# A change to a kernel

A Trainium2 kernel in raw Bass. Each change is traced through the code before it is run; then its result is given, and at the end why.

## The inputs

From the reference program:

~~~python
D_MODEL = 2048
BATCH = 1
SEQ = 256
DEPTH = 1
SSM_WIDTH = D_MODEL // 2
SSM_GROUP = 16
SSM_GROUPS = SSM_WIDTH // SSM_GROUP
SSM_STATE = 64
ATTN_WIDTH = D_MODEL - SSM_WIDTH
HEAD_DIM = 128
N_HEADS = ATTN_WIDTH // HEAD_DIM
DILATED_BRANCHES = ((128, 1), (512, 4), (2048, 16))
FFN_HIDDEN = ((8 * D_MODEL + 3 * 256 - 1) // (3 * 256)) * 256
IN_PROJ_WIDTH = SSM_WIDTH + 3 * ATTN_WIDTH
N_MOD = 6
DT_MIN = 1e-3
DT_MAX = 1e-1
NORM_EPS = 1e-6
MASK_VALUE = -1e30
DEPTH_2 = 2
GRID_W = 64
CTX_LEN = 256
ROPE_THETA = 10000.0
Q_BLOCK = 128
LN_EPS = 1e-6
RMS_EPS = 1e-6
A_HEADS = 8
A_Q_LORA = 768
A_KV_LORA = 512
A_NOPE = 128
A_ROPE = 64
A_V = 128
A_SCALE = (A_NOPE + A_ROPE) ** -0.5
B_HEADS = 8
B_KV_HEADS = 2
B_GROUP = B_HEADS // B_KV_HEADS
B_HEAD_DIM = 128
B_SCALE = B_HEAD_DIM ** -0.5
A_WIDTH = A_HEADS * A_V
B_WIDTH = B_HEADS * B_HEAD_DIM
ATTN_WIDTH_2 = A_WIDTH + B_WIDTH
C_EXPAND = 2
C_WIDTH = C_EXPAND * D_MODEL
C_GROUPS = 16
N_EVEN = (DEPTH_2 + 1) // 2
def setup_inputs(seed=0):
    out = dict(first_inputs(seed))
    for name, value in second_inputs(seed + 1).items():
        if name != "x":
            out[name + "_2"] = value
    return out
def setup_inputs(seed=0):
    import zlib
    import numpy as np
    out = dict(_drawn_inputs(seed))
    spreads = {}
    factors = {'norm1_w': 8.0,
     'ssm_a_re': 64.0,
     'ssm_a_im': 64.0,
     'ssm_log_dt': 64.0,
     'ssm_b_re': 64.0,
     'ssm_b_im': 64.0,
     'ssm_c_re': 64.0,
     'ssm_c_im': 64.0,
     'q_norm_w': 8.0,
     'k_norm_w': 8.0,
     'norm2_w': 8.0,
     'ctx_2': 8.0,
     'c_ctx_2': 5.682,
     'ada_b_2': 8.0,
     'ln_b_2': 4.135,
     'w_in_attn_2': 3.416,
     'wq_b_2': 8.0,
     'q_lora_norm_2': 8.0,
     'kv_lora_norm_2': 8.0,
     'wkv_b_2': 5.081,
     'q_norm_b_2': 24.734,
     'k_norm_b_2': 26.119,
     'w_out_attn_2': 3.517}
    for name, (base, spread) in spreads.items():
        noise = np.random.default_rng([zlib.crc32(name.encode()), seed]).standard_normal(out[name].shape)
        drawn = base * np.exp(spread * noise) if base else spread * noise
        out[name] = __import__('jax').numpy.asarray(drawn.astype(out[name].dtype))
    for name, factor in factors.items():
        out[name] = (out[name] * factor).astype(out[name].dtype)
    return out
~~~

## The kernel

This version passes the check below. Parts that the changes do not touch are left out, as marked.

~~~python
from contextlib import ExitStack
import numpy as np
import concourse.bass as bass
from concourse import mybir
P = 128
D = 2048
S = 256
TT = S // P
KT = D // P
CW = 512
F32 = mybir.dt.float32
F32R = mybir.dt.float32r
# ... lines 13 to 35 left out
U_AIN = U_CTX + 3 * UPC
# ... lines 37 to 39 left out
COLS = {}
_o = 0
for _n, _w in (("c", 16), ("c2", 16), ("cctx", 16), ("n1", 16), ("n2", 16), ("bada", 96), ("bada2", 96), ("qn", 1),
               ("kn", 1), ("ssmd", 8), ("ql", 6), ("kvl", 4), ("are", 32), ("aim", 32), ("ldt", 32), ("slope", 8)):
    COLS[_n] = slice(_o, _o + _w)
    _o += _w
NCOLS = _o
def at(n, per=0, i=None):
    return n if i is None else i * per + n
class Chain:
# ... lines 50 to 54 left out
    def wait(self):
        if self.i is None:
# ... lines 57 to 65 left out
def program(nc, dram, out):
    ctx = ExitStack()
    sem_names = {}
    def sem(name):
        if name not in sem_names:
            sem_names[name] = ctx.enter_context(nc.semaphore(name))
        return sem_names[name]
    def sb(stack, name, shape, dt=F32):
        return stack.enter_context(nc.sbuf_tensor(name, shape, dt))
    raw = sb(ctx, "raw", [P, RING, 2, CW])
    a1 = ExitStack()
    start_slots = sb(a1, "start_slots", [P, 8, 2 * CW])
    a1.close()
    whi = sb(ctx, "whi", [P, SPLITS, 2, CW], F32R)
# ... lines 80 to 86 stand in the diff
    a1.close()
    hh = sb(ctx, "hh", [P, KT, S], F32R)
    hl = sb(ctx, "hl", [P, KT, S], F32R)
    x = sb(ctx, "x", [P, TT, D])
    xacc = sb(ctx, "xacc", [P, TT, D])
    ident = sb(ctx, "ident", [P, P])
    ones = sb(ctx, "ones", [P, P])
    cols = sb(ctx, "cols", [P, NCOLS])
    cond = sb(ctx, "cond", [P, 48])
    modc = sb(ctx, "modc", [P, 192])
    modx = sb(ctx, "modx", [P, 32])
    mscalex = sb(ctx, "mscalex", [P, KT])
    mscale = sb(ctx, "mscale", [P, KT])
    stat = sb(ctx, "stat", [P, TT, 4, 6])
    mv = sb(ctx, "mv", [P, TT, 2])
    rstd = sb(ctx, "rstd", [P, TT, 1])
    ms = sb(ctx, "ms", [P, TT, 1])
    mhalf = sb(ctx, "mhalf", [P, 32])
    psum = ctx.enter_context(nc.psum_tensor("psum", [P, 8, CW], F32))
    h32 = sb(ctx, "h32", [P, 2, 2, S])
    aim2 = sb(ctx, "aim2", [P, 2, 2, PAIRS])
    msq = sb(ctx, "msq", [P, TT, 16])
    rqk = sb(ctx, "rqk", [P, TT, 16])
    neg = sb(ctx, "neg", [P, TT])
    den = sb(ctx, "den", [P, TT])
    rden = sb(ctx, "rden", [P, 2, TT])
    qcol = sb(ctx, "qcol", [P, 1])
    d4 = sb(ctx, "skip_columns", [P, PAIRS])
# ... lines 115 to 123 left out
    s_acc, s_red, s_mod = sem("ada_ops"), sem("ada_reduced"), sem("mod_ready")
    s_slot = [sem(f"ada_slot_landed{j}") for j in range(8)]
    s_zc, s_aused, s_condz, s_sel = sem("cond_windows_zero"), sem("ada_round_used"), sem("cond_windows_ready"), sem("select_ready")
    s_arow, s_atr, s_mcol = sem("ada_row"), sem("ada_row_turned"), sem("ada_columns")
    arow = h32[:].rearrange("p a b c -> p (a b c)")[:, 0:CW]
    block = ctx.enter_context(nc.Block())
    def w_rows(w, kt, kn):
        return w.rearrange("(k p) n -> p k n", p=P)[:, kt:kt + kn]
    def load(sp, u, src, w=CW, per=0, i=None):
        kn = src.shape[1]
        if i is not None or u >= RING:
            sp.wait_ge(s_lo, at(u - RING + 1, per, i))
        sp.dma_start(raw[:, u % RING, 0:kn, 0:w], src).then_inc(s_raw[u % RING], 16)
    def high(act, u, w=CW, kn=2, per=0, i=None):
        act.wait_ge(s_raw[u % RING], 16 * (u // RING + 1) + (16 if u >= U_AIN + UPC else 0))
        if i is not None or u >= SPLITS:
            act.wait_ge(s_mm, at(u - SPLITS + 1, per, i))
        nc.scalar.copy(whi[:, u % SPLITS, 0:kn, 0:w], raw[:, u % RING, 0:kn, 0:w]).then_inc(s_hi, 1)
    def low(dve, u, w=CW, kn=2, per=0, i=None):
        dve.wait_ge(s_hi, at(u + 1, per, i))
        if i is not None or u >= SPLITS:
# ... lines 145 to 147 left out
    def multiply(pe, u, tiles, kt, last_kt, w=CW, kn=2, per=0, i=None, first_kt=0):
        pe.wait_ge(s_lo, at(u + 1, per, i))
        for k in range(kn):
            for ah, al, t, bank in tiles:
                o = psum[:, bank, 0:w]
                a = slice(t * P, t * P + P)
# ... lines 154 to 168 left out
    def lat(b0):
        return [(hh, hl, t, b0 + t) for t in range(TT)]
    PE_PAIRS = (0, 1, 2, 3, 4, 5, 6, 7, 8, 9, 12, 13, 14)
    PE_SETS = ((0, 4, 1), (4, 2, 1), (6, 4, 1), (10, 3, 2))
# ... lines 173 to 205 left out
    def rounds_pe(pe, r0, r1):
        for r in range(r0, r1):
            n = r // 8
            st = next(k for k, (p0, np_, v) in enumerate(PE_SETS) if p0 <= n < p0 + np_)
            p0, np_, vectors = PE_SETS[st]
            if r == 8 * p0:
                if st == 0:
                    pe.wait_ge(s_condz, 4)
                elif SET_BANKS[st][0] == SET_BANKS[st - 1][1]:
                    pe.wait_ge(s_mcol, st)
                else:
                    pe.wait_ge(s_arow, st)
            pi = n - p0
            for e in range(2):
                _, landed, count = slot(2 * r + e)
                pe.wait_ge(landed, count)
            for half in range(2):
                for e in range(2):
                    kt, g = (2 * r + e) % 16, 2 * half + e
# ... lines 225 to 236 stand in the diff
    def set_turn_pe(pe, st):
        pe.wait_ge(s_arow, st + 1)
# ... lines 239 to 246 stand in the diff
                ins = nc.tensor.matmul(o[:, 4 * half + j], arow[:, j * P:(j + 1) * P], sel[:, half, 0:n],
                                       start=True, stop=True)
        ins.then_inc(s_atr, 1)
    def set_store_dve(dve, st):
        p0, np_, vectors = PE_SETS[st]
        c0, n = 8 * PE_PAIRS[p0], 8 * np_
# ... lines 253 to 259 stand in the diff
    def ada_src(q):
        if q < 24:
            w, c = dram["w_ada"][0], q
        elif q < 36:
            w, c = dram["ada_w_2"][0], q - 24
        else:
# ... lines 266 to 276 left out
    acc = powers[:].rearrange("p a b -> p (a b)")
    def ada_sum(dve, q, kt):
        g = pair_rank(q)
        if kt == 0 and g:
            dve.wait_ge(s_red, g)
        dve.wait_ge(s_slot[kt % 4], 16 * (SLOT_USES[1] + 4 * g + kt // 4 + 1))
        c0 = 0 if q < 24 else 16
        w, s = arawf[:, 1024 * (kt % 4):1024 * (kt % 4) + 1024], cond[:, c0 + kt:c0 + kt + 1]
        if kt == 0:
            ins = nc.vector.tensor_scalar(acc, w, s, None, ALU.mult)
        else:
# ... lines 288 to 298 stand in the diff
    def ada_store(dve, q):
        dve.wait_ge(s_red, pair_rank(q) + 1)
        bias = cols[:, COLS["bada"].start + 4 * q:COLS["bada"].start + 4 * q + 8]
        nc.vector.tensor_tensor(modc[:, 4 * q:4 * q + 8], psum[:, 6, 0:8], bias, ALU.add).then_inc(s_mod, 1)
    s_dual, s_dred = sem("two_vector_ops"), sem("two_vector_reduced")
    def dual_load(sp, kt):
# ... lines 305 to 307 left out
    def dual_sum(dve, kt):
# ... lines 309 to 312 left out
        for v in range(2):
            s = cond[:, 16 + 16 * v + kt:17 + 16 * v + kt]
            if kt == 0:
                ins = nc.vector.tensor_scalar(acc2[:, v], w, s, None, ALU.mult)
            else:
                ins = nc.vector.scalar_tensor_tensor(out=acc2[:, v], in0=w, scalar=s, in1=acc2[:, v],
                                                     op0=ALU.mult, op1=ALU.add)
# ... lines 320 to 336 stand in the diff
        for t in range(TT):
            for c in range(4):
                ch(nc.vector.bn_stats(stat[:, t, c], src[:, t, c * CW:(c + 1) * CW]))
        norm_rest_dve(dve, ch, k, src, xn, rms)
    def norm_rest_dve(dve, ch, k, src, xn, rms, beside=None):
        ch.wait()
# ... lines 343 to 356 left out
        for cs in (slice(0, CW), slice(CW, D)):
            for t in range(TT):
                if rms:
                    ins = nc.vector.tensor_scalar(xn[:, t, cs], src[:, t, cs], rstd[:, t], None, ALU.mult)
                else:
                    ins = nc.vector.tensor_scalar(xn[:, t, cs], src[:, t, cs], mv[:, t, 0:1], rstd[:, t],
# ... lines 363 to 367 left out
    def turn_pe(pe, k, xn, kn, r0=0, r1=8, banks=(4, 5)):
        pe.wait_ge(s_xn, 2 * kn + 1)
        for r in range(r0, r1):
# ... lines 371 to 374 left out
            for j in range(2):
                for t in range(TT):
                    kt = 2 * r + j
                    ins = nc.tensor.transpose(psum[:, banks[r % 2], j * S + t * P:j * S + t * P + P],
                                              xn[:, t, kt * P:(kt + 1) * P], ident[:])
# ... lines 380 to 401 left out
    def gate_dve(dve, k, col0, diag, r0=0, r1=4):
        for r in range(r0, r1):
# ... lines 404 to 406 left out
            for j in range(4):
                c = col0 + 4 * r + j
                ins = nc.vector.tensor_scalar(diag[:, r % 2, j * P:(j + 1) * P], ident[:], modc[:, c:c + 1], None,
                                              ALU.mult)
            ins.then_inc(s_diag, 1)
    def gate_pe(pe, k, diag, bank=6, r0=0, r1=4):
        for r in range(r0, r1):
# ... lines 414 to 417 left out
            nc.tensor.matmul(psum[:, bank], ones[:], diag[:, r % 2], start=True, stop=True).then_inc(s_grow, 1)
    def gate_act(act, k, row, bank=6, r0=0, r1=4):
        for r in range(r0, r1):
            act.wait_ge(s_grow, 4 * k + r + 1)
            nc.scalar.copy(row[:, r * CW:(r + 1) * CW], psum[:, bank]).then_inc(s_growc, 1)
# ... lines 423 to 465 left out
    s_mh, s_ones = sem("minus_half"), sem("ones")
    TWO_PI = 2.0 * np.pi
# ... lines 468 to 471 left out
    PI_IN = float(np.nextafter(np.float32(np.pi), np.float32(0)))
    def ssm_params_dve(dve, ch):
# ... lines 474 to 477 left out
        are, aim = cols[:, COLS["are"]], cols[:, COLS["aim"]]
        dt, lg, th, mag, kk, r, r2, cs, sn, nr, dn, zr, zi, t0, t1 = small[:15]
# ... lines 480 to 493 left out
        V.tensor_scalar(r2, r2, -1.0, float(np.pi / 2), ALU.mult, ALU.add).then_inc(s_arg, 1)
        dve.wait_ge(s_fun, 4)
        ar, ai = apow[:, 0, :, 0], apow[:, 1, :, 0]
        tt(ar, mag, cs, ALU.mult)
# ... lines 498 to 520 left out
        def double(pw, n):
            br, bi = (pw[:, q, :, n - 1:n].broadcast_to([P, PAIRS, n]) for q in range(2))
            pr, pi = pw[:, 0, :, 0:n], pw[:, 1, :, 0:n]
# ... lines 524 to 526 left out
            tt(tb, pi, bi, ALU.mult)
            tt(pw[:, 0, :, n:2 * n], ta, tb, ALU.subtract)
            tt(ta, pr, bi, ALU.mult)
            tt(tb, pi, br, ALU.mult)
# ... lines 531 to 542 left out
    def windows_dve(dve, ch):
        V = nc.vector
        for h in range(2):
            gs = slice(16 * h, 16 * h + 16)
# ... lines 547 to 556 left out
    def reads_dve(dve, ch):
# ... lines 558 to 560 left out
        for b in range(2):
            g = slice(16 * b, 16 * b + 16)
# ... lines 563 to 574 left out
    def ssm_params_act(act):
        act.wait_ge(s_const, 16)
        nc.scalar.activation(small[0], cols[:, COLS["ldt"]], ACT.Exp).then_inc(s_fun, 1)
# ... lines 578 to 596 left out
    def window_turn_pe(pe, g0, g1):
        pe.wait_ge(s_W, 1 + g0 // 8)
        for g in range(g0, g1):
            if g >= 4:
                pe.wait_ge(s_bt4, g - 3)
            for j in range(4):
                ins = nc.tensor.transpose(psum[:, g % 4, j * P:(j + 1) * P], W[:, j % 2, 2 * g + j // 2]
                                          .rearrange("p i c -> p (i c)"), ident[:])
# ... lines 605 to 627 left out
    def skip_act(act):
        for i in range(4):
            for pp in range(4):
                ins = nc.scalar.copy(d4[32 * i:32 * i + 32, pp::4], cols[32 * pp:32 * pp + 32, COLS["ssmd"]])
# ... lines 632 to 634 left out
    def u_turn_pe(pe, b):
# ... lines 636 to 640 left out
        for f in range(4):
            for t in range(TT):
                ft = 4 * b + f
                ins = nc.tensor.transpose(psum[:, 4 + f // 2, (f % 2) * S + t * P:(f % 2) * S + t * P + P],
                                          proj[:, t, ft * P:(ft + 1) * P], ident[:])
# ... lines 646 to 673 left out
    def scan(pool, ch, b):
        h = hs[:, b]
        hv = h.rearrange("p r g (c j) -> p r g c j", j=8)
        g = slice(16 * b, 16 * b + 16)
# ... lines 678 to 701 left out
        for ro, pi, ei, op in ((0, 0, 0, ALU.add), (0, 1, 1, ALU.subtract), (1, 0, 1, ALU.add), (1, 1, 0, ALU.add)):
            pw = pw4[:, pi, g, 0:7].unsqueeze(2).broadcast_to([P, 16, 7, 7])
# ... lines 704 to 706 left out
            if (ro, pi) == (1, 1):
# ... lines 708 to 747 left out
    def a1_square_act(act, qq, half):
        act.wait_ge(s_inev, 3 * half + qq + 3)
        if qq + 2 * half:
            act.wait_ge(s_sqr, qq + 2 * half)
        for t in range(TT):
            for h in range(4 * half, 4 * half + 4):
# ... lines 754 to 757 left out
    def a1_mean_dve(dve, half):
        dve.wait_ge(s_sqr, 2 * half + 2)
        v = msq[:].rearrange("p t (q h) -> p t q h", q=2)[:, :, :, 4 * half:4 * half + 4]
        nc.vector.tensor_scalar(v, v, 1.0 / HD, RMS_EPS, ALU.mult, ALU.add).then_inc(s_ms, 1)
    def a1_norms_pool(pool, half):
        pool.wait_ge(s_ms, half + 1)
        e = mhalf[:].rearrange("p (t q h) -> p t q h", t=TT, q=2)[:, :, :, 0:4]
        v, r = (a[:].rearrange("p t (q h) -> p t q h", q=2)[:, :, :, 4 * half:4 * half + 4] for a in (msq, rqk))
# ... lines 766 to 778 left out
    def a1_turn_pe(pe, h, i=None):
# ... lines 780 to 782 left out
        if i is not None or h >= 1:
            pe.wait_ge(s_qkT, at(h, 1, i))
        for qq in range(2):
            for t in range(TT):
                ins = nc.tensor.transpose(psum[:, 2, qq * S + t * P:qq * S + t * P + P], staged[:, t, qq], ident[:])
        ins.then_inc(s_qkt, 1)
    def a1_qkT_act(act, h, i=None):
        act.wait_ge(s_qc, 1)
        act.wait_ge(s_qkt, at(h + 1, 1, i))
        if i is not None or h >= 1:
            act.wait_ge(s_sc, at(h, 1, i))
        nc.scalar.activation(qkT[:, 0], psum[:, 2, 0:S], ACT.Copy, scale=qcol[:, 0:1])
        nc.scalar.activation(qkT[:, 1], psum[:, 2, S:2 * S], ACT.Copy, scale=cols[:, COLS["kn"]]).then_inc(s_qkT, 1)
    def a1_scores_pe(pe, h, i=None):
        pe.wait_ge(s_qkT, at(h + 1, 1, i))
        if i is not None or h >= 1:
# ... lines 799 to 803 left out
    def a1_max_dve(dve, ch, h, i=None):
        dve.wait_ge(s_sc, at(h + 1, 1, i))
        if i is not None or h >= 1:
            dve.wait_ge(s_pt, at(h, 1, i))
        sl = cols[:, bass.ds(at(COLS["slope"].start + h, 1, i), 1)]
# ... lines 809 to 814 left out
    def a1_exp_act(act, h, i=None):
        act.wait_ge(s_mx, at(h + 1, 1, i))
        for t in range(TT):
            ins = nc.scalar.activation(prob[:, t], prob[:, t], ACT.Exp, bias=neg[:, t:t + 1])
# ... lines 819 to 826 left out
    def a1_pturn_pe(pe, h, i=None):
# ... lines 828 to 830 left out
        if i is not None or h >= 1:
            pe.wait_ge(s_pT, at(h, 1, i))
        for kt in range(2):
            for t in range(TT):
                ins = nc.tensor.transpose(psum[:, 0, kt * S + t * P:kt * S + t * P + P],
                                          prob[:, t, kt * P:(kt + 1) * P], ident[:])
# ... lines 837 to 942 left out
    def pairs_dve(dve, u0, steps, evac=None, ch=None, ch_per=0, before_last=None):
        def step(i, first=False):
            for j in range(2 * UPC):
# ... lines 946 to 950 left out
                if i is None and j in (g, g + 1):
# ... lines 952 to 960 left out
    def pairs_pe(pe, u0, steps, s_ev, b0=0, beside=None):
        def step(i, first=False, beside=None):
            for j in range(2 * UPC):
# ... lines 964 to 966 left out
                multiply(pe, u0 + j, lat(b0 + 2 * c), 2 * (j % UPC), KT - 1, per=2 * UPC, i=i)
# ... lines 968 to 1189 left out
    def in_dve(dve, ch):
        for n in range(44):
            if n < 8:
                turn_dve(dve, 0, h32, mscale, modc[:, 0:16], n, n + 1)
# ... lines 1194 to 1258 left out
        dve.wait_ge(s_mcol, 2)
# ... lines 1260 to 1301 left out
    def gated(dve, ch, c, per, i, u0, dst, src, scale, s_ev, row, mixed_tmp, b0=0):
# ... lines 1303 to 1306 left out
        b = b0 + 2 * (c % 2)
        cs = bass.ds(at(c * CW, per * CW, i), CW)
        ch(nc.vector.tensor_tensor(mixed_tmp, psum[:, b:b + 2], row[:, cs].unsqueeze(1).broadcast_to([P, TT, CW]), ALU.mult))
        ch.wait()
        nc.vector.scalar_tensor_tensor(out=dst[:, :, cs], in0=src[:, :, cs], scalar=scale, in1=mixed_tmp,
                                       op0=ALU.mult, op1=ALU.add).then_inc(s_ev, 1)
        dve.wait_ge(s_ev, at(c + 1, per, i))
        for t in range(TT):
            ch(nc.vector.bn_stats(stat[:, t, at(c, per, i)], dst[:, t, cs]))
# ... lines 1316 to 1334 left out
    class Hidden:
        def __init__(self, name, u0, wg, wu, wd, gcol, ucol, steps, fourier):
            self.u0, self.wg, self.wu, self.wd, self.gcol, self.ucol = u0, wg, wu, wd, gcol, ucol
            self.steps, self.fourier = steps, fourier
# ... lines 1339 to 1347 left out
    def hidden_sp(sp, H, c, q=None, perq=0, lo=0):
        n = 24 if not isinstance(c, int) or c > 0 else 16
        before = (c - 1) * CW if isinstance(c, int) else sp.snap((c - 1) * CW)
        for j in range(n):
# ... lines 1352 to 1354 left out
            else:
                jj = j - 16
                rows = H.wd.rearrange("(k p) n -> k p n", p=P)[bass.ds(4 * (c - 1) + 2 * (jj % 2), 2)]
                src = rows.rearrange("k p n -> p k n")[:, :, (jj // 2) * CW:(jj // 2 + 1) * CW]
            load(sp, src=src, **H.unit(c, j))
            if not H.fourier and c == 0 and j == 15:
                sp.wait_ge(s_oev, 4)
            if H.fourier and c == 0 and j == 15:
                tables_sp(sp)
            if not H.fourier and c == 9 and j == 0:
                sp.wait_ge(s_acc, 16 * 8)
                sp.dma_start(actx, dram["ctx_2"][0].rearrange("(t p) n -> p t n", p=P)).then_inc(s_ctx, 16)
            if q is not None and j in ADA24:
                for kt in range(2 * ADA24.index(j), 2 * ADA24.index(j) + 2):
                    ada_load(sp, q, kt)
            if not H.fourier and 1 <= c <= 8:
# ... lines 1371 to 1415 left out
    def hidden_act(act, H, c):
        first = isinstance(c, int) and c == 0
        if first:
            turn_act(act, 4 if H.fourier else 1, h32, hh, 0, 4)
            high(act, **H.unit(c, 4))
        for j in range(4 if first else 0, 16 if first else 24):
            if not first:
                for r in range(2):
                    if j == PARTS_AT[H.fourier][r]:
                        hidden_high_act(act, H, c, r)
# ... lines 1426 to 1432 stand in the diff
                    gate_act(act, 1, row2, 7, r, r + 1)
            if not H.fourier and c == 10 and j in range(6, 21, 2):
                turn_act(act, 2, h32, ch_h, j // 2 - 3, j // 2 - 2)
            if H.fourier and c == 6 and j in (14, 16, 20, 22):
                r = (14, 16, 20, 22).index(j)
                gate_act(act, 3, row2, 7, r, r + 1)
            if H.fourier and j == 23:
# ... lines 1440 to 1442 left out
            if first and 5 <= j < 9:
                turn_act(act, 4 if H.fourier else 1, h32, hh, j - 1, j)
        if H.fourier and first:
# ... lines 1446 to 1452 left out
    def hidden_up_dve(dve, H, c):
        dve.wait_ge(s_mm, H.used(c, 15))
        later = not isinstance(c, int) or c >= 1
        if H.fourier:
# ... lines 1457 to 1487 left out
    def first_turn_dve(dve, H, r0, r1):
        if H.fourier:
            turn_dve(dve, 4, h32, mscale, modc[:, 144:160], r0, r1)
        else:
            turn_dve(dve, 1, h32, mscale, modc[:, 48:64], r0, r1)
    def hidden_dve(dve, H, c, q=None, perq=0, lo=0):
        first, second = (isinstance(c, int) and c == v for v in (0, 1))
        n = 16 if first else 24
        if first:
            first_turn_dve(dve, H, 0, 3)
            if H.fourier:
                low(dve, H.u0 + 3)
            first_turn_dve(dve, H, 3, 4)
        for j in range(4 if first else 0, n):
            if not first:
                for r in range(2):
                    if j == PARTS_AT[H.fourier][r]:
                        hidden_low_dve(dve, H, c, r)
                if second and j == 3 and not H.fourier:
                    hidden_up_dve(dve, H, 0)
                if not second and j in (1, 3):
                    hidden_add_dve(dve, H, c - 1, 2 + j // 2)
                if H.fourier and j == 7:
                    hidden_product_dve(dve, H, c - 1)
# ... lines 1512 to 1521 stand in the diff
                    if j in (18, 19):
                        ctx_stats_dve(dve, chd[0], j - 18)
                    if j == 21:
                        ctx_norm_dve(dve, chd[0])
                if H.fourier and c == 6:
                    if j == 10:
# ... lines 1528 to 1530 left out
                if not H.fourier and c == 10 and j in range(4, 19, 2):
                    turn_dve(dve, 2, h32, mscalex, modx[:, 0:16], j // 2 - 2, j // 2 - 1, (7, 7))
                if second and j == 21:
                    dve.wait_ge(s_zero, 3 if H.fourier else 1)
# ... lines 1535 to 1537 left out
            if first and j < 8:
                first_turn_dve(dve, H, j, j + 1)
            if q is not None and j in ADA24:
                for kt in range(2 * ADA24.index(j), 2 * ADA24.index(j) + 2):
                    ada_sum(dve, q, kt)
            if not H.fourier and not first and c <= 8 and j in (18, 20):
# ... lines 1544 to 1550 stand in the diff
        for n in (2, 3):
            hidden_add_dve(dve, H, c - 1, n)
        hidden_product_dve(dve, H, c - 1)
        for r in range(2):
            hidden_low_dve(dve, H, c, r)
        for jj in range(8):
# ... lines 1557 to 1561 left out
    def hidden_tail_dve(dve, ch, H, n):
        cs = slice(n * CW, (n + 1) * CW)
        o = xacc[:, :, cs]
# ... lines 1565 to 1570 left out
        ch(nc.vector.tensor_tensor(o, o, row2[:, cs].unsqueeze(1).broadcast_to([P, TT, CW]), ALU.mult))
        ch.wait()
        ch(nc.vector.scalar_tensor_tensor(out=x[:, :, cs], in0=x[:, :, cs], scalar=ALPHA, in1=o, op0=ALU.mult, op1=ALU.add))
        ch.wait()
        for t in range(TT):
            ch(nc.vector.bn_stats(stat[:, t, n], x[:, t, cs]))
    def last_norm_dve(dve, ch):
# ... lines 1578 to 1587 left out
        for t in range(TT):
            for b in range(2):
                cs = slice(1024 * b, 1024 * b + 1024)
                nc.vector.scalar_tensor_tensor(out=x[:, t, cs], in0=x[:, t, cs], scalar=rstd[:, t], in1=lnb[:, cs],
                                               op0=ALU.mult, op1=ALU.add).then_inc(s_post, 1)
    def hidden_dft1_pe(pe, H, c):
# ... lines 1594 to 1596 left out
        for t in range(TT):
            for g in range(2):
                for half in range(2):
                    ins = nc.tensor.matmul(psum[:, 2 + t, g * S:(g + 1) * S],
                                           ub[:, g, half * S + t * P:half * S + t * P + P], dft[:, half],
                                           start=(half == 0), stop=(half == 1))
        ins.then_inc(H.f1, 1)
    def hidden_dft2_pe(pe, H, c):
# ... lines 1605 to 1607 left out
        for g in range(2):
            for half in range(2):
                o = psum[:, 2 + g, half * S:(half + 1) * S]
                for t in range(TT):
                    nc.tensor.matmul(o[:, 0:129], dfts[:, 2 * g + t, half * P:half * P + P], dft[:, t, 0:129],
                                     start=(t == 0), stop=(t == TT - 1))
                for t in range(TT):
                    ins = nc.tensor.matmul(o[:, 129:256], dfts[:, 2 * g + t, S + half * P:S + half * P + P], dft2[:, t, 1:128],
# ... lines 1616 to 1631 left out
    def hidden_pe(pe, H, c, q=None, perq=0, lo=0):
        first = isinstance(c, int) and c == 0
        later = not isinstance(c, int) or c >= 2
        k, kn = (4, 5) if H.fourier else (1, 1)
        if first:
            turn_pe(pe, k, xn, kn, 0, 4)
        for j in range(16 if first else 24):
# ... lines 1639 to 1652 left out
            if not first:
                if H.fourier and j == 3:
                    hidden_dft2_pe(pe, H, c - 1)
                if H.fourier and j == 19:
                    hidden_dft1_pe(pe, H, c)
            if not H.fourier and 1 <= c <= 8 and j in (5, 11, 17):
# ... lines 1659 to 1667 stand in the diff
            if H.fourier and c == 6 and j in (11, 13, 17, 19):
                r = (11, 13, 17, 19).index(j)
                gate_pe(pe, 3, diag, 7, r, r + 1)
            if not H.fourier and c == 10 and j in range(2, 17, 2):
# ... lines 1672 to 1677 stand in the diff
        c = H.steps
        if H.fourier:
            hidden_dft2_pe(pe, H, c - 1)
        for jj in range(8):
            hidden_down_pe(pe, H, c, jj, {"u": H.u0 + 24 * c - 8 + jj})
    ffn = Hidden("ffn", U_FFN, dram["w_ffn_gate"][0], dram["w_ffn_up"][0], dram["w_ffn_down"][0], 0, 0, FFN_CH, False)
    fou = Hidden("fourier", U_FOU, dram["w_in_fourier_2"][0], dram["w_in_fourier_2"][0], dram["w_out_fourier_2"][0],
# ... lines 1685 to 1692 left out
    acc2 = lng[:].rearrange("p (v n) -> p v n", v=2)
# ... lines 1694 to 1752 left out
    def ctx_norm_dve(dve, ch):
        ch(nc.vector.tensor_scalar(mscalex[:], modx[:, 16:32], 1.0, None, ALU.add))
# ... lines 1755 to 1804 left out
    def tail_dve(dve, ch, n):
        cs = slice(n * CW, (n + 1) * CW)
        o = xacc[:, :, cs]
# ... lines 1808 to 1810 left out
        nc.vector.tensor_tensor(o, o, row2[:, cs].unsqueeze(1).broadcast_to([P, TT, CW]), ALU.mult).then_inc(ffn.dv, 1)
        dve.wait_ge(ffn.dv, 4 * FFN_CH - 3 + n)
        ch(nc.vector.tensor_tensor(x[:, :, cs], x[:, :, cs], o, ALU.add))
        ch.wait()
        for t in range(TT):
            ch(nc.vector.bn_stats(stat[:, t, n], x[:, t, cs]))
    def ctx_dve(dve, ch):
# ... lines 1818 to 1822 left out
        for k in range(-8, 3 * UPC):
# ... lines 1824 to 1827 left out
            if k == 4:
                ch(nc.vector.tensor_scalar(mscale[:], modc[:, 112:128], 1.0, None, ALU.add))
                norm_rest_dve(dve, ch, 3, x, xn, False)
            if 11 <= k < 19:
                turn_dve(dve, 3, h32, mscale, modc[:, 96:112], k - 11, k - 10)
            low(dve, U_CTX + k, CTX[k // UPC][1] if k >= 0 else CW)
    AIN = ((0, 512, 0), (512, 320, 2), (768, 512, 4), (2368, 512, 0), (1344, 512, 2), (1856, 512, 4))
    def ain_sp(sp):
        w = dram["w_in_attn_2"][0]
        for a in range(6 * UPC):
            c, wd, b = AIN[a // UPC]
            u, rows = U_AIN + a, w_rows(w, 2 * (a % UPC), 2)
            if a // UPC == 1:
                load(sp, u, rows[:, :, c:c + S], S)
                sp.dma_start(raw[:, u % RING, :, S:S + ROPE], rows[:, :, 1280:1344]).then_inc(s_raw[u % RING], 16)
            else:
                load(sp, u, rows[:, :, c:c + wd], wd)
# ... lines 1845 to 1874 left out
    def z_stats_dve(dve, ch, g):
# ... lines 1876 to 1890 left out
        k = slice(0, 2) if g == 0 else slice(2, 6)
# ... lines 1892 to 1898 left out
    def z_mean_dve(dve, g):
        dve.wait_ge(s_sq, (1, 3)[g])
        k = slice(22, 30) if g == 0 else slice(6, 22)
# ... lines 1902 to 1937 left out
    def rope(ch, v, heads, n, table, tmp, done=None):
        V = nc.vector
        t = tmp[:, 0:heads * n].rearrange("p (h e) -> p h e", h=heads)
        cs = table[:, 0:n].unsqueeze(1).broadcast_to([P, heads, n])
# ... lines 1942 to 1946 left out
        ch(V.tensor_tensor(v, v, cs, ALU.mult))
        ch.wait()
        ins = V.tensor_tensor(v, v, t, ALU.add)
        ch(ins)
        ch.wait()
        if done is not None:
# ... lines 1953 to 1978 left out
    def z_pool(pool, g):
        k = (slice(0, 2), slice(2, 6), slice(22, 30), slice(6, 22))[g]
        pool.wait_ge(s_m2, g + 1)
        nc.gpsimd.tensor_tensor(r6[:, k], ms6[:, k], mhalf[:, 0:k.stop - k.start], ALU.pow).then_inc(s_r2, 1)
    def z_turn_pe(pe, r):
# ... lines 1984 to 1990 left out
        for j in range(4):
# ... lines 1992 to 1995 left out
            ins = nc.tensor.transpose(psum[:, 6 + r % 2, j * P:(j + 1) * P], src, ident[:])
        ins.then_inc(s_zt, 1)
    def z_turn_act(act, r):
        act.wait_ge(s_zt, r + 1)
        if r < 3:
            for j in range(2):
                c = COLS["ql"].start + 2 * r + j
                ins = nc.scalar.activation(cqTh[:, 2 * r + j], psum[:, 6 + r % 2, j * S:(j + 1) * S], ACT.Copy,
                                           scale=cols[:, c:c + 1])
        else:
            c = COLS["kvl"].start + r - 3
            ins = nc.scalar.activation(ckvTh[:, r - 3], psum[:, 6 + r % 2], ACT.Copy, scale=cols[:, c:c + 1])
        ins.then_inc(s_zh, 1)
    def z_turn_dve(dve, r):
        dve.wait_ge(s_zh, r + 1)
        for j in range(2 if r < 3 else 1):
            if r < 3:
                c, i0, o, h = (COLS["ql"].start + 2 * r + j, psum[:, 6 + r % 2, j * S:(j + 1) * S],
                               cqTl[:, 2 * r + j], cqTh[:, 2 * r + j])
            else:
                c, i0, o, h = COLS["kvl"].start + r - 3, psum[:, 6 + r % 2], ckvTl[:, r - 3], ckvTh[:, r - 3]
            ins = nc.vector.scalar_tensor_tensor(out=o, in0=i0, scalar=cols[:, c:c + 1], in1=h.bitcast(F32),
                                                 op0=ALU.mult, op1=ALU.subtract)
        ins.then_inc(s_zl, 1)
    def k_turn_pe(pe, r):
# ... lines 2021 to 2025 left out
        for j in range(2 if r == 0 else 4):
            if r == 0:
                ins = nc.tensor.transpose(psum[0:64, 6, j * P:(j + 1) * P], kpe[:, j], ident[:])
            else:
                ins = nc.tensor.transpose(psum[:, 8 - r, j * P:(j + 1) * P], kvb[:, j, (r - 1) * HD:r * HD], ident[:])
# ... lines 2031 to 2091 left out
    def head_turn_pe(pe, i, k):
# ... lines 2093 to 2100 left out
        for t in range(TT):
            if k < 2:
                nc.tensor.transpose(psum[:, 0, t * P:(t + 1) * P], qp[:, t, 192 * k:192 * k + 128], ident[:])
                ins = nc.tensor.transpose(psum[0:64, 0, S + t * P:S + (t + 1) * P], qp[:, t, 192 * k + 128:192 * k + 192],
                                          ident[:])
            else:
                h = head(i, k)
                ins = nc.tensor.transpose(psum[:, 0, t * P:(t + 1) * P], qb[:, t, h * HD:(h + 1) * HD], ident[:])
        if k < 2:
            for t in range(4):
                ins = nc.tensor.transpose(psum[:, 1, t * P:(t + 1) * P], kvp[:, t, 256 * k:256 * k + 128], ident[:])
        ins.then_inc(s_ta, 1)
    def head_scores_pe(pe, i, k):
# ... lines 2114 to 2117 left out
        for t in range(TT):
            a = slice(t * P, t * P + P)
# ... lines 2120 to 2125 left out
    def head_pturn_pe(pe, i, k):
# ... lines 2127 to 2131 left out
        for kt in range(4):
            for t in range(TT):
                o = (kt % 2) * S + t * P
                ins = nc.tensor.transpose(psum[:, 4 + kt // 2, o:o + P], prob2[:, t, kt * P:(kt + 1) * P], ident[:])
# ... lines 2136 to 2140 left out
        for kt in range(4):
# ... lines 2142 to 2186 left out
        ins = nc.scalar.copy(qT2[:, 0], psum[:, 0, 0:S])
# ... lines 2188 to 2191 left out
    def head_exp_act(act, i, k):
# ... lines 2193 to 2196 left out
        for t in range(TT):
            nc.scalar.activation(prob2[:, t], psum[:, 2 + t], ACT.Exp, bias=neg[:, t:t + 1],
# ... lines 2199 to 2275 left out
    def gate_mult_dve(dve, half):
        dve.wait_ge(s_ge, 2 * half + 2)
        dve.wait_ge(s_y2, 8 * half + 8)
        for b, y in enumerate((yA, qb)):
            v = y[:, :, CW * half:CW * half + CW]
# ... lines 2281 to 2372 left out
    def mid_norm_dve(dve, ch):
# ... lines 2374 to 2389 left out
        nc.vector.tensor_copy(neg[:, 0:1], cols[:, 0:1]).then_inc(s_xn, 2)
    def post_norm_dve(dve, ch, k, gain, bias):
# ... lines 2392 to 2396 left out
        for t in range(TT):
            ins = nc.vector.tensor_tensor(x[:, t], x[:, t], bias, ALU.add)
# ... lines 2399 to 2402 left out
    def rest_sp(sp):
# ... lines 2404 to 2417 left out
        pairs_sp(sp, U_AOUT + 2 * UPC, dram["w_out_attn_2"][0], 1, c0=2 * CW, order=KORD)
        fourier_steps(sp, lambda c, q, per, lo: hidden_sp(sp, fou, c, q, per, lo))
        hidden_end_sp(sp, fou)
        for t in range(TT):
            for b in range(2):
                sp.wait_ge(s_post, 3 + 2 * t + b)
                cs = slice(1024 * b, 1024 * b + 1024)
                sp.dma_start(out[0, t * P:(t + 1) * P, cs], x[:, t, cs]).then_inc(s_out, 16)
# ... lines 2426 to 2449 left out
    def rest_dve(dve, ch):
# ... lines 2451 to 2454 left out
        ch(nc.vector.tensor_scalar(mscale[:], modc[:, 160:176], 1.0, None, ALU.add))
# ... lines 2456 to 2473 left out
    def _(sp):
        sp.dma_start(cols[:], dram["cols"]).then_inc(s_const, 16)
        sp.dma_start(ident[:], dram["ident"]).then_inc(s_one, 16)
# ... lines 2477 to 2483 left out
        ffn_steps(sp, lambda c, q, per, lo: hidden_sp(sp, ffn, c, q, per, lo))
        hidden_end_sp(sp, ffn)
        rest_sp(sp)
    @block.gpsimd
    def _(pool):
# ... lines 2489 to 2494 stand in the diff
        nc.gpsimd.memset(kt4[:], 0.0).then_inc(s_ktz, 1)
        norm_pool(pool, 0)
        turn_pool(pool, 0, h32, hh, hl)
        scan(pool, ch, 0)
        a1_norms_pool(pool, 0)
# ... lines 2500 to 2507 left out
    def _(act):
        act.wait_ge(s_const, 16)
        nc.scalar.activation(cond[:], cols[:, 0:48], ACT.Silu).then_inc(s_sil, 1)
        act.wait_ge(s_zc, 1)
        for v, c in enumerate(("c", "c2")):
            nc.scalar.activation(condz[:, v, :, 3], cols[:, COLS[c]], ACT.Silu).then_inc(s_condz, 1)
        nc.scalar.activation(condz[:, 1, :, 7], cols[:, COLS["cctx"]], ACT.Silu).then_inc(s_condz, 2)
# ... lines 2515 to 2531 left out
    def _(dve):
        ch = Chain(dve, s_chd)
        chd.append(ch)
        dve.wait_ge(s_const, 16)
        dve.wait_ge(s_one, 16)
# ... lines 2537 to 2544 stand in the diff
        nc.vector.tensor_scalar(qcol[:], cols[:, COLS["qn"]], HD ** -0.5, None, ALU.mult).then_inc(s_qc, 1)
        windows_dve(dve, ch)
        norm_dve(dve, ch, 0, x, xn, True)
        reads_dve(dve, ch)
        set_store_dve(dve, 0)
        dve.wait_ge(s_mcol, 1)
        ch(nc.vector.scalar_tensor_tensor(out=mscale[:], in0=modc[:, 16:32], scalar=1.0, in1=cols[:, COLS["n1"]],
# ... lines 2552 to 2554 left out
        def before_ffn():
            set_store_dve(dve, 2)
            dve.wait_ge(s_mcol, 3)
            ch(nc.vector.scalar_tensor_tensor(out=mscale[:], in0=modc[:, 64:80], scalar=1.0, in1=cols[:, COLS["n2"]],
# ... lines 2559 to 2592 left out
    ctx.close()
# ... lines 2594 to 2596 left out
def shape_tables():
# ... lines 2598 to 2601 left out
    ang = 2 * np.pi * (np.outer(np.arange(S), np.arange(S)) % S) / S
    dft = np.concatenate([np.cos(ang), np.sin(ang)], 1) / 16
    out = {
        "dist": np.where(n > 0, d, 1e33).astype(np.float32), "count": n.astype(np.float32),
        "ident": np.eye(P, dtype=np.float32),
# ... lines 2607 to 2609 left out
    for name, rot in (("rope_a", 64), ("rope_b", 128)):
# ... lines 2611 to 2613 left out
        cs, sn = np.cos(a).astype(np.float32), np.sin(a).astype(np.float32)
        out[name] = np.concatenate([np.repeat(cs, 2, 1), np.stack([-sn, sn], 2).reshape(S, rot)], 1)
    return out
def kernel(**inputs):
# ... lines 2618 to 2630 left out
    parts = {
        "c": col(a["c"]), "c2": col(a["c_2"]), "cctx": col(a["c_ctx_2"]), "n1": col(a["norm1_w"]),
        "n2": col(a["norm2_w"]), "bada": col(a["b_ada"]), "bada2": col(a["ada_b_2"]), "qn": col(a["q_norm_w"]),
# ... lines 2634 to 2637 left out
    arrays = {
        "cols": np.concatenate([parts[k] for k in COLS], 1),
# ... lines 2640 to 2649 left out
    dram = {k: nc.dram_tensor("in_" + k, v.shape, F32, kind="ExternalInput").ap() for k, v in arrays.items()}
# ... lines 2651 to 2654 left out
~~~

## The check

Each version is built for the chip and then run in the instruction-level simulator with its race detector on. The run must end, and the outputs must be finite and agree with the reference within bounds. A version can fail by a data race, a semaphore race, a deadlock, NaN or inf, wrong values, a read of memory that it has not written, or a refusal by the build. The simulator fills memory that was never written with NaN and refuses most reads of bytes that still belong to an earlier tile.

## Change 1, to the kernel above

~~~diff
--- before.py
+++ after.py
@@ -80,7 +80,8 @@
     wlo = sb(ctx, "wlo", [P, SPLITS, 2, CW], F32R)
     araw = sb(ctx, "araw", [P, 4, 2, CW])
     condz = sb(ctx, "cond_windows", [P, 2, KT, 35])
-    sel = sb(ctx, "select", [P, 2, 8])
+    sel = sb(ctx, "select", [P, 2, 32])
+    onez = sb(ctx, "ones_window", [P, 63])
     powers = sb(ctx, "powers", [P, 2, CW])
     a1 = ExitStack()
     pre = sb(a1, "ssm_preparation", [P, 16 * CW])
@@ -225,12 +226,15 @@
                     ins = nc.tensor.matmul(psum[32 * g:32 * g + 32, SET_BANKS[st][0]],
                                            condz[:, vectors - 1, kt, 3 - pi:35 - pi],
                                            slot(2 * r + e)[0][:, half * CW:(half + 1) * CW], start=(pi == 0 and kt < 2),
-                                           stop=(pi == np_ - 1 and kt >= 14), tile_position=(0, 32 * g))
+                                           stop=(st < 3 and pi == np_ - 1 and kt >= 14), tile_position=(0, 32 * g))
             ins.then_inc(s_aused, 1)
     def set_rounds(st):
         return 8 * (PE_SETS[st][0] + PE_SETS[st][1])
     def set_row_act(act, st):
         act.wait_ge(s_aused, set_rounds(st))
+        if st == 3:
+            act.wait_ge(s_red, 8)
+            act.wait_ge(s_dred, 1)
         if st:
             act.wait_ge(s_atr, st)
         nc.scalar.copy(arow, psum[:, SET_BANKS[st][0]]).then_inc(s_arow, 1)
@@ -239,8 +243,8 @@
         pe.wait_ge(s_sel, 1)
         if st:
             pe.wait_ge(s_mcol, st)
-        np_, vectors = PE_SETS[st][1:]
-        n = 4 * (vectors - 1) + np_
+        np_ = PE_SETS[st][1]
+        n = 18 if st == 3 else np_
         o = psum[:, 7, 0:8 * n].rearrange("p (r c) -> p c r", c=8)
         for half in range(2):
             for j in range(4):
@@ -253,7 +257,11 @@
         bias = cols[:, COLS["bada"].start + c0:COLS["bada"].start + c0 + n]
         dve.wait_ge(s_atr, st + 1)
         if vectors == 2:
-            nc.vector.tensor_tensor(modx[:, 0:n], psum[:, 7, 32:32 + n], bias, ALU.add)
+            b0 = COLS["bada"].start
+            for o, row, k in ((modx[:, 0:n], 4, c0), (modx[:, 24:32], 17, 120), (modc[:, 80:96], 8, 80),
+                              (modc[:, 128:176], 10, 128), (modc[:, 120:128], 16, 120)):
+                w = o.shape[1]
+                nc.vector.tensor_tensor(o, psum[:, 7, 8 * row:8 * row + w], cols[:, b0 + k:b0 + k + w], ALU.add)
         nc.vector.tensor_tensor(modc[:, c0:c0 + n], psum[:, 7, 0:n], bias, ALU.add).then_inc(s_mcol, 1)
     def pair_rank(q):
         return (q - 20) // 2 if q < 24 else (q - 28) // 2
@@ -288,11 +296,22 @@
             dve.wait_ge(s_acc, 16 * g + kt)
             ins = nc.vector.scalar_tensor_tensor(out=acc, in0=w, scalar=s, in1=acc, op0=ALU.mult, op1=ALU.add)
         ins.then_inc(s_acc, 1)
+    def row_sum(pe, a, row, stop=False):
+        for half in range(2):
+            for e in range(2):
+                g, cs = 2 * half + e, slice(2 * P * e, 2 * P * e + 2 * P)
+                ins = nc.tensor.matmul(psum[32 * g:32 * g + 32, 7, cs], onez[:, 31 - row:63 - row],
+                                       a[:, half * CW + 2 * P * e:half * CW + 2 * P * e + 2 * P], start=False, stop=stop,
+                                       tile_position=(0, 32 * g))
+        return ins
     def ada_reduce(pe, q):
         g = pair_rank(q)
         pe.wait_ge(s_acc, 16 * (g + 1))
-        if g:
-            pe.wait_ge(s_mod, g)
+        if g < 8:
+            row_sum(pe, acc, 8 + g).then_inc(s_red, 1)
+            return
+        if g > 8:
+            pe.wait_ge(s_mod, g - 8)
         for j in range(8):
             ins = nc.tensor.matmul(psum[:, 6, j:j + 1], acc[:, j * P:(j + 1) * P], ones[:, 0:1], start=True, stop=True)
         ins.then_inc(s_red, 1)
@@ -320,17 +339,8 @@
         ins.then_inc(s_dual, 1)
     def dual_reduce(pe):
         pe.wait_ge(s_dual, 16)
-        pe.wait_ge(s_mod, 8)
-        for v in range(2):
-            for j in range(8):
-                ins = nc.tensor.matmul(psum[:, 6, 8 * v + j:8 * v + j + 1], acc2[:, v, j * P:(j + 1) * P], ones[:, 0:1],
-                                       start=True, stop=True)
-        ins.then_inc(s_dred, 1)
-    def dual_store(dve):
-        dve.wait_ge(s_dred, 1)
-        bias = cols[:, COLS["bada"].start + 120:COLS["bada"].start + 128]
-        nc.vector.tensor_tensor(modc[:, 120:128], psum[:, 6, 0:8], bias, ALU.add)
-        nc.vector.tensor_tensor(modx[:, 24:32], psum[:, 6, 8:16], bias, ALU.add)
+        row_sum(pe, acc2[:, 0], 16)
+        row_sum(pe, acc2[:, 1], 17, True).then_inc(s_dred, 1)
     s_st, s_rs, s_xn = sem("norm_stats"), sem("norm_rstd"), sem("normed")
     s_tp, s_h32, s_hh, s_hl = sem("turned"), sem("turned32"), sem("turned_high"), sem("turned_low")
     def norm_dve(dve, ch, k, src, xn, rms):
@@ -1426,7 +1436,7 @@
             if j == 11:
                 hidden_silu_act(act, H, c)
             if not H.fourier and c == 9:
-                if j == 2:
+                if j == 3:
                     set_row_act(act, 3)
                 if j in (14, 16, 20, 22):
                     r = (14, 16, 20, 22).index(j)
@@ -1512,10 +1522,10 @@
                 if j == 19:
                     hidden_up_dve(dve, H, c)
                 if not H.fourier and c == 9:
-                    if j == 8:
+                    if j == 9:
                         set_store_dve(dve, 3)
-                        dual_store(dve)
                     if j == 10:
+                        dve.wait_ge(s_mcol, 4)
                         gate_dve(dve, 1, 80, diag, 0, 2)
                     if j in (15, 17):
                         gate_dve(dve, 1, 80, diag, 2 + (j - 15) // 2, 3 + (j - 15) // 2)
@@ -1544,7 +1554,7 @@
                 dual_sum(dve, 2 * (c - 1) + (j - 18) // 2)
         if H.fourier and first:
             hidden_up_dve(dve, H, 0)
-        if q is not None:
+        if q is not None and H.fourier:
             ada_store(dve, q)
     def hidden_end_dve(dve, ch, H):
         c = H.steps
@@ -1659,9 +1669,8 @@
                 r = R_FFN + 3 * (c - 1) + j // 6
                 rounds_pe(pe, r, r + 1)
             if not H.fourier and c == 9:
-                if j == 4:
+                if j == 5:
                     set_turn_pe(pe, 3)
-                    dual_reduce(pe)
                 if j in (11, 13, 17, 19):
                     r = (11, 13, 17, 19).index(j)
                     gate_pe(pe, 1, diag, 7, r, r + 1)
@@ -1672,6 +1681,8 @@
                 ctx_turn_pe(pe, j // 2 - 1)
             if q is not None and j == 19:
                 ada_reduce(pe, q)
+            if not H.fourier and c == 8 and j == 23:
+                dual_reduce(pe)
         if H.fourier and first:
             hidden_dft1_pe(pe, H, c)
     def hidden_end_pe(pe, H):
@@ -2489,6 +2500,9 @@
         ch = Chain(pool, s_chp)
         nc.gpsimd.memset(mhalf[:], -0.5).then_inc(s_mh, 1)
         nc.gpsimd.memset(sel[:], 0.0)
+        nc.gpsimd.memset(onez[:, 0:31], 0.0)
+        nc.gpsimd.memset(onez[:, 32:63], 0.0)
+        nc.gpsimd.memset(onez[:, 31:32], 1.0)
         nc.gpsimd.memset(condz[:], 0.0).then_inc(s_zc, 1)
         nc.gpsimd.memset(ones[:], 1.0).then_inc(s_ones, 1)
         pool.wait_ge(s_mh, 1)
@@ -2537,8 +2551,8 @@
         dve.wait_ge(s_zc, 1)
         for half in range(2):
             rows = slice(64 * half, 64 * half + 64)
-            ins = nc.vector.tensor_tensor(sel[rows, half], ident[rows, 64 * half:64 * half + 8],
-                                          ident[rows, 64 * half + 32:64 * half + 40], ALU.add)
+            ins = nc.vector.tensor_tensor(sel[rows, half], ident[rows, 64 * half:64 * half + 32],
+                                          ident[rows, 64 * half + 32:64 * half + 64], ALU.add)
         ins.then_inc(s_sel, 1)
         ssm_params_dve(dve, ch)
         dve.wait_ge(s_x, 16)
~~~

### Trace

1. The hunks in order.
   - `sel` widens from [P,2,8] to [P,2,32]; `onez` [P,63] is new. Growth is 192 + 252 = 444 bytes per partition.
   - `rounds_pe` drops the stop flag for set 3.
   - `set_row_act(3)` gains waits on `s_red` 8 and `s_dred` 1.
   - `set_turn_pe(3)` goes from n = 7 to n = 18, filling 144 columns of bank 7.
   - `set_store_dve(3)` does five extra adds into `modx` and `modc`.
   - `row_sum` is new; `ada_reduce` of ranks 0 to 7 accumulates into rows 8 to 15 of bank 7. Ranks 8 and up stay in bank 6, and `s_mod` now counts from rank 8.
   - `dual_reduce` goes to rows 16 and 17; `dual_store` is removed.
   - At c = 9 the ACT, PE and DVE steps move to j = 3, 5 and 9, with a DVE wait on `s_mcol` 4 at j = 10.
   - `ada_store` now runs only for Fourier; `dual_reduce` moves to c = 8, j = 23.
   - Pool memsets `onez`; the `sel` slices widen to 32.

2. Space: the ring constants and many tensors are left out, so no total can be formed. Growth is under half a KiB.

3. First writers of `onez`: Pool writes 0:31, 32:63 and 31:32, which cover 0:63, before `condz` with `.then_inc(s_zc, 1)`. Could PE read it early? ACT waits `s_zc` 1 before giving `s_condz`, and PE waits `s_condz` 4 at its first round. The memsets have no increment of their own. The Trainium skill's GPSIMD page says each Q7 core goes to the next instruction after finishing its share, and an instruction completes when all eight cores are done; each core writes its own partitions, so completion of the `condz` memset implies the earlier ones. Ordered.

4. `sel`: for half 1, rows 64:128 get `ident[rows, 64:96] + ident[rows, 96:128]`, both inputs starting at the same partition. Row 64+r and row 96+r select column r, for r to 31. The other halves stay zero from the memset, which DVE follows through `s_zc`. For sets 0 to 2, n = `np_`, which equals the old 4·0 + `np_`.

5. The window: `onez[:, 31-row:63-row]` puts the one at index `row`. Row 8 gives 23:55, index 8; row 17 gives 14:46, index 17. All lie inside 0:63. Group g = 2·half + e writes columns 256e to 256e+255 from `a[half*512 + 256e ...]`. For half 1, e 1 that is a[768:1024] into partitions 96:128, columns 256:512. No source column is skipped or doubled.

6. What holds the untouched half of rows 8 to 17 in each group? The round matmuls write all 32 rows by 512 columns. `condz[:,1]` is nonzero only at columns 3 and 7, so window 3-pi:35-pi gives rows pi and 4+pi, at most 6. Rows 8 to 17 therefore hold zeros, and summing e = 0 and 1 through `sel` gives the full vector. The zeros that `row_sum` adds elsewhere are harmless, as `acc` is finite.

7. Is the written bit set before the first `start=False` row sum? Set 3 starts at round 80. Its kt 0 starts groups 0 and 2, kt 1 groups 1 and 3, each full width. That is c = 1, j = 5, provided `R_FFN` is 80, which 24 rounds over c = 1 to 8 imply. `ada_reduce` is at j = 19, later on PE. The Trainium skill's PSUM page says a start clears only the bank in the written quadrants, and PE matmuls complete in order; later rounds all carry start False. The sums survive. The missing stop on some columns has no effect on hardware by that page.

8. Is bank 7 the row bank of set 3? `SET_BANKS` is left out. Bank 6 was the reduce bank and c = 9 gates use 7, which fits 7; it is not settled by a printed line.

9. Row mapping. Ranks: q = 20, 22 give 0, 1, at bias columns 80:96; ranks 2 to 7 are q = 32 to 42, columns 128:176. The store takes row 8 width 16 to `modc[:, 80:96]`, psum 64:80; row 10 width 48 to 128:176, psum 80:128; row 16 at 128:136 to 120:128; row 17 at 136:144 to `modx[:, 24:32]`. Row 4 width 24 to `modx[:, 0:24]` is 32:56, pairs 12 to 14 of the context vector. All biases match, and 144 columns are all written by n = 18. Each add has one PSUM input, as VectorE permits.

10. `acc` reuse: `ada_sum` at kt 0 waits `s_red` g, so rank 0 is read before rank 1 overwrites. Rank 8 in Fourier waits `s_red` 8. The removed `ada_store` wait is thus replaced. PE's dropped `s_mod` wait protected bank 6, which ranks 0 to 7 no longer touch.

11. `s_mod` in Fourier: rank 8 waits nothing, its store brings 1, and rank 9 waits `s_mod` 1. Could some left-out line still wait for 8 or 10? The printed waits on `s_mod` are only those changed; left-out lines cannot be settled.

12. Deadlock at c = 8: PE at j = 23 waits `s_dual` 16. DVE issues kt 14 and 15 at j = 18 and 20, waiting on earlier PE units and loads. Then ACT at c = 9, j = 3 waits `s_aused` 104, `s_red` 8 and `s_dred` 1, all on PE before c = 9. PE at j = 5 waits `s_arow` 4 from ACT j = 3; DVE at j = 9 waits `s_atr` 4 from PE j = 5. No cycle appears.

13. Bank 7 conflicts: ACT reads after `s_dred`, whose matmul is the last writer. PE turns after `s_arow` 4. DVE reads after `s_atr` 4. The gate matmuls from j = 11 need diagonals (their exact wait is left out) that DVE builds after `dve.wait_ge(s_mcol, 4)`. That increment is on the last of six adds on a FIFO engine, so it also follows the five unmarked ones. It also covers the gate's reads of `modc` 80:96 that the old `s_dred` chain ordered, and the `modx` read at j = 21.

14. `arow` is `h32`; first turns end in c = 0 and context turns begin in c = 10, so moving the copy to j = 3 meets no printed user. `acc2` is read by PE before `s_dred`, still incremented once; later reuse of `lng` is left out.

15. Weighing: no printed line yields a fault. The riskiest access is the accumulation into bank 7 beside the open group, closed by `start=(pi == 0 and kt < 2)` at round 80 ahead of j = 19, with the read closed by `act.wait_ge(s_dred, 1)`. The remaining doubt is an unseen wait on `s_mod`, the unseen bank table and the space. The forecast is a pass.

Verdict before the run: it passes the check (chance of passing: 80 in 100).

### Result

The version passed the check. It also gave the right result on a Trainium2 chip.

## Why change 1 passed

A near version failed with a data race:

~~~text
RaceCondition: Single-core race (core 0)
READ(modc) without proper synchronization with prior op WRITE(modc) which is DVE instruction #860, but this READ is only synchronized with DVE instructions through #852.
Prior Instruction I-7965 : DVE TensorTensor out=[dt.float32@modc_set+80:[[192, 128], [1, 16]]] in=[dt.float32@psum_set+3648:[[4096, 128], [1, 16]], dt.float32@cols_set+160:[[396, 128], [1, 16]]] op=AluOpType.add 
[cut]
~~~

From that version to this one:

~~~diff
--- before.py
+++ after.py
@@ -1526,4 +1526,5 @@
                         set_store_dve(dve, 3)
                     if j == 10:
+                        dve.wait_ge(s_mcol, 4)
                         gate_dve(dve, 1, 80, diag, 0, 2)
                     if j in (15, 17):
~~~

The easiest place to break was the gate's read of `modc` 80:96 on the engine that has just written it. Set 3's store now fills those columns with the entry `(modc[:, 80:96], 8, 80)`, in place of the earlier `ada_store`. In the kernel before the change, the removed `dual_store` waited `s_dred`, and its producer on PE had waited `s_mod` 8, so the stores were known complete. That chain is gone.

Its replacement is `dve.wait_ge(s_mcol, 4)` ahead of `gate_dve(dve, 1, 80, diag, 0, 2)`; `s_mcol` is raised by the sixth add of `set_store_dve(dve, 3)`.

The near version differs only by that line. Its message names the write as DVE #860, `modc` +80, width 16, from psum +3648. Bank 7 starts at 7·512 = 3584, and 64 further is row 8. The reader was known to be synchronized only through #852. The message as printed does not name the reading instruction; it is likely `gate_dve`'s first `tensor_scalar`.

The rule is that queue order on VectorE does not make a same-engine read-after-write safe. The Trainium skill's VectorE page states it, and the message enforces it. The near version on a chip: not run.

The trace in hindsight. Step 13 decided it: it named `dve.wait_ge(s_mcol, 4)`, the old `s_dred` chain and the reads of `modc` 80:96, which is the pair behind the near version's race. Step 15 ranked the bank 7 accumulation as riskier, and no shown run tests that.

The recounts hold: 444 bytes, round 80 as set 3's first, 104 for `s_aused`, 144 columns, and six adds.

Steps 2, 7, 8, 11 and 14 left doubts on unprinted lines: space, `R_FFN`, `SET_BANKS`, other waits on `s_mod`, and later use of `lng`. The pass, with the right result on a chip, shows that none of them breaks this version.

To carry over. When a change moves a VectorE write into a later store and removes the block whose wait ordered it, check that a semaphore raised by that store or a later VectorE compute instruction is waited on, or that an explicit drain stands, before the next VectorE read of those columns, since sharing a queue is not enough.
